# A change to a kernel

A Trainium2 kernel in Tile for eight cores. Each change is traced through the code before it is run; then its result is given, and at the end why.

## The inputs

From the reference program:

~~~python
D_MODEL = 1024
BATCH = 1
SEQ = 512
DEPTH = 2
MIX_WIDTH = D_MODEL
CONV_WIDTH = MIX_WIDTH // 2
ATT_WIDTH = MIX_WIDTH - CONV_WIDTH
HEAD_DIM = 64
N_ATT_HEADS = ATT_WIDTH // HEAD_DIM
N_CONV_GROUPS = CONV_WIDTH // HEAD_DIM
CONV_K = 3
N_MEM = 256
N_XHEADS = 4
XHEAD_DIM = D_MODEL // N_XHEADS
D_FF = 2816
Q_BLOCK = 128
EPS = 1e-6
IN_COLS = 3 * CONV_WIDTH + 3 * ATT_WIDTH + N_ATT_HEADS
SPLITS = [CONV_WIDTH, 2 * CONV_WIDTH, 3 * CONV_WIDTH,
          3 * CONV_WIDTH + ATT_WIDTH, 3 * CONV_WIDTH + 2 * ATT_WIDTH,
          3 * CONV_WIDTH + 3 * ATT_WIDTH]
N_A_LAYERS = DEPTH // 2
N_B_LAYERS = DEPTH - N_A_LAYERS
QB = 128
DA_HEAD_DIM = 64
DA_HEADS = D_MODEL // (2 * DA_HEAD_DIM)
DA_QK = DA_HEADS * 2 * DA_HEAD_DIM
DA_V = DA_HEADS * 2 * DA_HEAD_DIM
DA_IN = 2 * DA_QK + DA_V + DA_V
LAMBDA_INIT = tuple(0.8 - 0.6 * math.exp(-0.3 * l) for l in range(N_A_LAYERS))
SB_HEAD_DIM = 64
SB_HEADS = D_MODEL // SB_HEAD_DIM
SB_W = SB_HEADS * SB_HEAD_DIM
def setup_float32(seed=0):
    out = dict(first_inputs(seed))
    for name, value in second_inputs(seed + 1).items():
        if name != "x":
            out[name + "_2"] = value
    return out
def setup_float32(seed=0):
    import zlib
    import numpy as np
    out = dict(_drawn_inputs(seed))
    spreads = {}
    factors = {'g_xattn': 4.27,
     'a_norm_2': 3.448,
     'a_q_norm_2': 8.0,
     'a_k_norm_2': 6.895,
     'a_lq1_2': 3.239,
     'a_subln_2': 5.957,
     'kv_norm_2': 7.131,
     'b_norm_2': 7.203}
    for name, (base, spread) in spreads.items():
        noise = np.random.default_rng([zlib.crc32(name.encode()), seed]).standard_normal(out[name].shape)
        drawn = base * np.exp(spread * noise) if base else spread * noise
        out[name] = __import__('jax').numpy.asarray(drawn.astype(out[name].dtype))
    for name, factor in factors.items():
        out[name] = (out[name] * factor).astype(out[name].dtype)
    return out
def setup_inputs():
    return {k: jnp.asarray(v).astype(jnp.bfloat16) for k, v in setup_float32(0).items()}
~~~

## The kernel

This version passes the check below. Parts that the changes do not touch are left out, as marked.

~~~python
import heapq
import math
import numpy as np
import concourse.bass as bass
import concourse.tile as tile
from concourse import mybir
F32 = mybir.dt.float32
BF = mybir.dt.bfloat16
HF = mybir.dt.float16
ACT = mybir.ActivationFunctionType
ALU = mybir.AluOpType
AX = mybir.AxisListType
GROUPS = [list(range(8))]
ALLAX = ("core_a", "core_b", "hbm")
RB = 256
NB = 2
EPS = 1e-6
LI = 0.8 - 0.6 * math.exp(0.0)
NEG = -30000.0
PE = "pe"
def input_shard_spec():
    v2 = (None, ALLAX)
    c3 = (None, None, ALLAX)
    return {
        "x": c3,
        "g_ffn1": v2, "g_mix": v2, "g_xattn": v2, "g_ffn2": v2,
        "g_final": (ALLAX,), "a_norm_2": v2, "kv_norm_2": (ALLAX,), "b_norm_2": v2,
        "g_conv_out": v2, "g_att_out": v2, "b_f": v2, "w_conv": c3,
        "w_ffn1_down": c3, "w_ffn2_down": c3, "w_mix_out": c3, "w_xo": c3,
        "a_w_out_2": c3, "b_w_out_2": c3,
        "w_xq": (None, None, ("core_a", "core_b")),
    }
def _aliases():
    A = {"dgm0": ("y0", 1)}
    for b in "01":
        A.update({k + b: (t + b, n) for k, t, n in (
            ("dg0", "dg", 1), ("dg1", "mqT", 1), ("rby0", "rb", 1), ("rby1", "bs", 1), ("tmp", "cs", 1), ("xqT", "y", 1),
            ("sqb", "cs", 1), ("f", "sq", 1), ("fa", "th", 2), ("fin", "miney", 1))})
        A.update({"dsq%s0" % b: ("bs" + b, 1), "dsq%s1" % b: ("mqT" + b, 1)})
        A["rbo" + b] = ("dga%s1" % b, 1)
    return A
ALIASES = _aliases()
class Event:
    def __init__(self, n=1):
        self.n, self.t, self.waiters = n, 0, []
class Driver:
    def __init__(self):
        self.heap, self.seq, self.t, self.prev = [], 0, 0, None
        self.clk = {"pe": 0, "dve": 0, "act": 0, "pool": 0, "dma": 0}
    def op(self, eng, dur, hop=180):
        start = max(self.t - (120 if eng == self.prev else 0), self.clk[eng])
        self.prev = eng
        self.clk[eng] = start + dur
        self.t = start + dur + hop
    def push(self, t, gen, parent, prio):
        heapq.heappush(self.heap, (t, prio, self.seq, gen, parent))
        self.seq += 1
    def set(self, ev):
        ev.n -= 1
        ev.t = max(ev.t, self.t)
        if ev.n == 0:
            for one in ev.waiters:
                self.push(ev.t, *one)
            ev.waiters = []
    def run(self):
        while self.heap:
# ... lines 67 to 78 left out
            if isinstance(r, Event):
                if r.n <= 0:
                    self.push(max(t, r.t), gen, parent, prio)
                else:
                    r.waiters.append((gen, parent, prio))
            elif isinstance(r, list):
                p = [gen, t, len(r), parent]
                for g in r:
                    self.push(t, g, p, prio)
            elif isinstance(r, tuple):
                self.push(max(t, r[0]), gen, parent, prio)
            elif r is PE:
                self.push(t, self.at_pe(gen), parent, prio)
            else:
                self.push(t + r, gen, parent, prio)
    def at_pe(self, gen):
        while self.clk["pe"] > self.t + 50:
            yield (self.clk["pe"] - 40,)
        yield from gen
def _free(ap):
    n = 1
    for v in ap.shape[1:]:
        n *= v
    return n
class Timed:
    def __init__(self, eng, name, d):
        self.eng, self.name, self.d = eng, name, d
# ... lines 106 to 109 left out
        def call(*a, **k):
            aps = [v for v in list(a) + list(k.values()) if hasattr(v, "shape")]
            n = max([_free(v) for v in aps] or [1])
            dur = {"dve": 65 + 1.04 * n, "act": 100 + 0.82 * n, "pool": 660}[self.name]
            if attr == "tensor_tensor_scan":
                dur = 100 + 2.0 * n
            self.d.op(self.name, dur)
            return fn(*a, **k)
        return call
class TimedNC:
    def __init__(self, nc, d):
        self.nc = nc
        self.vector, self.scalar, self.gpsimd = Timed(nc.vector, "dve", d), Timed(nc.scalar, "act", d), Timed(nc.gpsimd, "pool", d)
        self.sync, self.tensor = nc.sync, nc.tensor
        self.inline_tensor = nc.inline_tensor
class Norm:
    def __init__(self):
        self.ready = Event()
class K:
    def __init__(self, tc, ins, outs):
        self.d = Driver()
        self.tc, self.nc, self.ins, self.outs = tc, TimedNC(tc.nc, self.d), ins, outs
        self.spid = self.nc.sync.partition_id()
        self.vpid = tc.nc.vector.partition_id()
        self.ppid = tc.nc.tensor.partition_id()
        self.ev = {}
        self.last_pe = None
        self.wt = {}
    def event(self, *key, n=1):
        if key not in self.ev:
            self.ev[key] = Event(n)
        return self.ev[key]
    def set(self, *key, n=1):
        self.d.set(self.event(*key, n=n))
    def mm(self, out, lhsT, rhs, start, stop):
        self.d.op("pe", max(_free(rhs) * 0.52 * (2 if rhs.dtype == F32 else 1), 35), 0 if not stop else 250)
        self.last_pe = self.nc.tensor.matmul(out, lhsT, rhs, start=start, stop=stop)
    def tr(self, out, in_, ident):
        self.d.op("pe", 70)
        self.last_pe = self.nc.tensor.transpose(out, in_, ident)
    def pools(self, es):
        tc = self.tc
        self.c = es.enter_context(tc.sbuf_pool(name="const", bufs=1))
        self.w = es.enter_context(tc.sbuf_pool(name="wts", bufs=1))
        self.s = es.enter_context(tc.sbuf_pool(name="work", bufs=1))
        self.g = es.enter_context(tc.sbuf_pool(name="gath", bufs=1))
        self.p = es.enter_context(tc.psum_pool(name="ps", bufs=1))
    def ps(self, shape, dt=F32, tag="mm", bufs=3):
        return self.p.tile(shape, dt, tag=tag, name=tag, bufs=bufs)
    def psS(self, dt=F32):
        return self.p.tile([128, 512], dt, tag="S", name="S", bufs=3)
    def st(self, shape, dt, tag, bufs=1):
        tag, bufs = ALIASES.get(tag, (tag, bufs))
        return self.s.tile(shape, dt, tag=tag, name=tag, bufs=bufs)
    def scr(self, b, i, off, n, dt=F32):
        size = 2 if dt != F32 else 4
        v = self.te[b][1 + i][:].rearrange("p r f -> p (r f)")
        return v[:, off // 4:(off + n * size + 3) // 4].bitcast(dt)[:, 0:n]
    def consts(self):
        nc, c, ins = self.nc, self.c, self.ins
        self.xr = c.tile([128, 4, 128], BF, name="xr")
# ... lines 171 to 181 left out
        self.id32 = c.tile([128, 128], F32, name="id32")
        nc.scalar.dma_start(out=self.id32[:], in_=eye_d[:])
        g1 = c.tile([128, 2], BF, name="g1")
        nc.scalar.dma_start(out=g1[:], in_=ins["g_ffn1"][:, :].rearrange("l p -> p l"))
        self.idb = c.tile([128, 128], BF, name="idb")
        self.idh = c.tile([128, 128], HF, name="idh")
        self.ones = c.tile([128, 128], F32, name="ones")
        self.half2 = c.tile([128, 2], F32, name="half2")
        self.mb = c.tile([128, 128], BF, name="mb")
        self.mbs = c.tile([128, 128], BF, name="mbs")
        self.tab = c.tile([128, 320], F32, name="tab")
        self.rope = self.tab[:, 256:320].rearrange("p (a b c) -> p a b c", a=4, b=2)
        self.nh = c.tile([128, 8], F32, name="nh")
        self.on1k = c.tile([128, 1], F32, name="on1k")
        self.zero = c.tile([128, 1], F32, name="zero")
        self.xT = [c.tile([128, RB], F32, name="xT%d" % b) for b in range(NB)]
        self.skT = c.tile([128, 512], HF, name="skT")
        self.svr = c.tile([128, 4, 128], HF, name="svr")
        self.gv = c.tile([128, 16], F32, name="gv")
# ... lines 201 to 207 left out
        self.mq = [c.tile([65, RB], F32, name="mq%d" % b) for b in range(NB)]
        for b in range(NB):
            nc.vector.memset(self.mq[b][64:65, :], 1.0)
        nc.vector.memset(self.ub[64:128, 0:2], 0.0)
        for b in range(NB):
            nc.vector.memset(self.tm[b][2][96:128, :], 0.0)
        nc.vector.tensor_copy(self.idb[:], self.id32[:])
        nc.vector.tensor_copy(self.gv[:, 0:2], g1[:])
        self.gi = {"g_ffn1": 0}
        self.d.t = 0
        for e in self.d.clk:
            self.d.clk[e] = 0
    def consts_late(self):
        nc = self.nc
        nc.sync.dma_start(out=self.tab[:], in_=self.tab_d[:])
    def gains(self):
        nc, c, ins = self.nc, self.c, self.ins
        self.gb = gb = c.tile([128, 16], BF, name="gb")
# ... lines 226 to 234 left out
        for n in ["a_norm_2", "b_norm_2"]:
            nc.sync.dma_start(out=gb[:, col:col + 1], in_=ins[n][:, :].rearrange("l p -> p l"))
            self.gi[n] = col
            col += 1
        nc.sync.dma_start(out=gb[0:64, col:col + 2], in_=ins["g_att_out"][:, :].rearrange("l p -> p l"))
        nc.sync.dma_start(out=gb[64:128, col:col + 2], in_=ins["g_conv_out"][:, :].rearrange("l p -> p l"))
        self.gi["g_y"] = col
        self.ncol = col + 2
        self.cwb = c.tile([128, 2, 3], BF, name="cwb")
        nc.sync.dma_start(out=self.cwb[64:128], in_=ins["w_conv"][:, :, :].rearrange("l k p -> p l k"))
        self.bfb = c.tile([1, 2], BF, name="bfb")
        nc.sync.dma_start(out=self.bfb[:], in_=ins["b_f"][:, :].rearrange("l o -> o l"))
        self.gmb = c.tile([128, 2, 8], BF, name="gmb")
        for l in range(2):
            nc.sync.dma_start(out=self.gmb[:, l, :], in_=ins["g_mem"][l, :].rearrange("(k p) -> p k", p=128))
        self.drow = c.tile([1, 512], BF, name="drow")
        for i, n in enumerate(["a_q_norm_2", "a_k_norm_2", "a_lq1_2", "a_lk1_2", "a_lq2_2", "a_lk2_2"]):
            nc.sync.dma_start(out=self.drow[:, i * 64:(i + 1) * 64], in_=ins[n][:, :])
        nc.sync.dma_start(out=self.drow[:, 384:512], in_=ins["a_subln_2"][:, :])
    def gains_cast(self):
        nc, c = self.nc, self.c
        nc.vector.tensor_copy(self.gv[:, 2:self.ncol], self.gb[:, 2:self.ncol])
        self.gfa = c.tile([128, 1], F32, name="gfa")
        nc.vector.tensor_mul(self.gfa[:], self.G("g_final"), self.G("a_norm_2"))
        self.cw = c.tile([128, 2, 3], F32, name="cw")
        nc.vector.tensor_copy(self.cw[64:128], self.cwb[64:128])
        self.bf = c.tile([1, 2], F32, name="bf")
        nc.vector.tensor_copy(self.bf[:], self.bfb[:])
        self.gm = c.tile([128, 2, 8], F32, name="gm")
        nc.vector.tensor_copy(self.gm[:], self.gmb[:])
        nc.vector.tensor_copy(self.idh[:], self.id32[:])
        nc.vector.tensor_copy(self.mb[:], self.tab[:, 0:128])
        nc.vector.tensor_copy(self.mbs[:], self.tab[:, 128:256])
    def da_consts(self):
        nc, c = self.nc, self.c
        r = self.st([1, 512], F32, "own0")[:]
        row = self.st([1, 400], F32, "own1")[:]
        nc.vector.tensor_copy(r, self.drow[:])
        nc.vector.memset(row, 0.0)
        nc.vector.tensor_scalar_mul(row[:, 0:64], r[:, 0:64], 0.125)
        nc.vector.tensor_scalar_mul(row[:, 64:128], r[:, 0:64], 0.125)
        nc.vector.tensor_copy(row[:, 128:192], r[:, 64:128])
        nc.vector.tensor_copy(row[:, 192:256], r[:, 64:128])
        nc.vector.tensor_scalar_mul(row[:, 256:384], r[:, 384:512], 0.5 * (1.0 - LI))
        nc.vector.tensor_mul(r[:, 0:64], r[:, 128:192], r[:, 192:256])
        nc.vector.tensor_mul(r[:, 64:128], r[:, 256:320], r[:, 320:384])
        sm = c.tile([1, 2], F32, name="lsm")
        nc.vector.tensor_reduce(sm[:], r[:, 0:128].rearrange("p (a b) -> p a b", a=2), axis=AX.X, op=ALU.add)
        nc.scalar.activation(sm[:], sm[:], ACT.Exp)
        nc.vector.scalar_tensor_tensor(row[:, 384:385], sm[:, 0:1], LI, sm[:, 1:2], op0=ALU.add, op1=ALU.subtract)
        yield PE
        ps = self.ps([128, 400])
        self.mm(ps[:], self.ones[0:1, :], row, True, True)
        self.dac = c.tile([128, 400], F32, name="dac")
        nc.vector.tensor_copy(self.dac[:], ps[:])
    def G(self, n, l=0):
        i = self.gi[n] + l
        return self.gv[:, i:i + 1]
    def buffers(self):
        g = self.g
        self.eh = [g.tile([128, 8, RB // 2], F32, name="eh%d" % b) for b in range(NB)]
        self.el = [g.tile([128, 8, RB // 2 + 4], F32, name="el%d" % b) for b in range(NB)]
        self.te = [[g.tile([128, 8, RB + 4], F32, name="te%d%d" % (b, k)) for k in range(3)] for b in range(NB)]
        self.tm = [[g.tile([128, RB], F32, name="tm%d%d" % (b, k)) for k in range(3)] for b in range(NB)]
        self.kT = g.tile([128, 512], F32, name="kT")
        self.vr = g.tile([128, 4, 64], F32, name="vr")
        self.ub = g.tile([128, 2 + 512], F32, name="ub")
        self.negc = g.tile([1, 512], F32, name="negc")
        self.nsem = 0
    def all_buffers(self):
        return [t[:] for t in self.eh + self.el + [t for ts in self.te for t in ts]]
    def allgather(self, out_ap, in_ap, pattern="R p f -> S p R f"):
        cc = self.cc
        r = cc.sems[self.nsem]
        self.nsem += 1
        inc = cc.remote_dma_broadcast_einops(out_ap, in_ap, remote_sem=r, repeat=pattern)
        cc.wait_inc(r, inc, acquire=[out_ap])
        d = self.d
        size = _free(in_ap) * (4 if in_ap.dtype == F32 else 2) * 1024
        d.clk["pool"] = max(d.t, d.clk["pool"]) + 150
        d.clk["dma"] = max(d.clk["pool"] + 500, d.clk["dma"]) + size * 2.9 / 1048.576
        return (d.clk["dma"] + 450,)
    def square(self, src, tag, scale=1.0):
        sq = self.st([128, RB], F32, tag)
        self.nc.scalar.activation(sq[:], src, ACT.Square, scale=scale)
        return sq
    def rstd(self, ms, k, tag, eps=False):
        rs = self.st([128, k], F32, "rs" + tag, 2)
        if eps:
            self.nc.vector.tensor_scalar_add(ms, ms, EPS)
        self.nc.gpsimd.tensor_tensor(rs[:], ms, self.nh[:, 0:k], op=ALU.pow)
        return rs
    def send_norm(self, b, gs, mode, final=False):
        print("EST", b, round(self.d.t), flush=True)
        return (yield from self.send_norm2(b, gs, mode, final))
    def send_norm2(self, b, gs, mode, final=False):
# ... lines 331 to 333 left out
        H = RB // 2
# ... lines 335 to 364 left out
        n = Norm()
        def norm():
            yield arr[-1]
            nc.vector.tensor_reduce(ss[:], el[:, :, H:H + ncol].rearrange("p r c -> p c r"), axis=AX.X, op=ALU.add)
            n.ss = ss
            n.rs = self.rstd(ss[:, 0:2], 2, str(b))
            yield 0
            dg = self.diag([n.rs[:, 0:1], n.rs[:, 1:2]], b)
            yield PE
            n.rb = self.bcast(dg, b)
            self.d.set(n.ready)
        self.d.push(self.d.t, norm(), None, b)
        return halves, arr, n
    def diag(self, cols, b, tag="dg"):
        dg = self.st([128, 2, 128], F32, tag + str(b), 1)
        for t in range(2):
            self.nc.vector.tensor_scalar_mul(dg[:, t, :], self.id32[:], cols[t])
        return dg
    def bcast(self, dg, b, tag="rb"):
        ps = self.ps([128, RB], tag="sm", bufs=2)
        self.mm(ps[:], self.ones[:], dg[:].rearrange("p a b -> p (a b)"), True, True)
        rb = self.st([128, RB], F32, tag + str(b), 1)
        self.nc.scalar.copy(rb[:], ps[:])
        return rb
    def x(self, b):
        return self.xT[b][:]
    def chunk(self, ps, pairs):
        n = len(pairs)
        for i, (a, r) in enumerate(pairs):
            self.mm(ps, a, r, i == 0, i == n - 1)
    def gate(self, dma):
        if self.last_pe is not None and self.d.t > 5000:
            self.tc.add_manual_dep(dma.ins, self.last_pe.ins.name, mybir.DependencyInfo(mybir.DependencyClass.Sync, mybir.DependencyReason.DATA), reason="weight pacing")
    def ld(self, out, in_):
        self.gate(self.nc.sync.dma_start(out=out, in_=in_))
        d = self.d
        run = in_.shape[-1] * 2
        size = in_.shape[0] * _free(in_) * 2 / 360 * (1 if run >= 512 else 2)
        d.clk["dma"] = max(d.t + 1000, d.clk["dma"]) + size
    def stream(self, items, bufs):
        for i, (key, t0, fn) in enumerate(items):
            if i >= bufs:
                yield self.event("done", items[i - bufs][0], n=2)
            if t0 > self.d.t:
                yield t0 - self.d.t
            yield from fn(key)
            self.set("w", key)
    def ld_gu(self, key):
        n, l = key[1:]
        gu = self.w.tile([128, 8, 2, 352], BF, tag="gu", name="gu", bufs=2)
        self.wt[key] = gu
        src = self.ins["w_%s_gu" % n][l].rearrange("(k p) (u c) -> p k u c", p=128, u=2)
        for u in range(2):
            for h in range(2):
                self.ld(gu[:, 4 * h:4 * h + 4, u, :], src[:, 4 * h:4 * h + 4, u, bass.ds(self.spid * 352, 352)])
                yield 1500
    def ld_dn(self, key):
        n, l = key[1:]
        dn = self.w.tile([128, 8, 3, 128], BF, tag="dn", name="dn", bufs=1)
        self.wt[key] = dn
        w = self.ins["w_%s_down" % n]
        for r in range(8):
            self.ld(dn[:, r, 0:2, :], w[l, r * 352:r * 352 + 256, :].rearrange("(p j) c -> p j c", j=2))
            if r % 3 == 2:
                yield 1000
        self.ld(dn[0:96, :, 2, :], w[l].rearrange("(r q) c -> q r c", r=8)[256:352, :, :])
        yield 1000
    def ld_wi(self, key):
        wi = self.w.tile([128, 8, 4, 128], BF, tag="gu", name="wi", bufs=2)
# ... lines 434 to 444 left out
    def ld_wo(self, key):
        wo = self.w.tile([128, 8, 128], BF, tag="wo", name="wo", bufs=2)
        self.wt[key] = wo
        if key[1] == "mix":
            w = self.ins["w_mix_out"][key[2]]
            self.ld(wo[64:128], w[0:512, :].rearrange("(r p) c -> p r c", p=64))
            self.ld(wo[0:64], w[512:1024, :].rearrange("(r p) c -> p r c", p=64))
        else:
            w = {"xo": "w_xo", "diff": "a_w_out_2", "sb": "b_w_out_2"}[key[1]]
            self.ld(wo[:], self.ins[w][key[2]].rearrange("(k p) c -> p k c", p=128))
        yield 1000
    def ld_wm(self, key):
        l = key[1]
        wm = self.w.tile([128, 8, 448], BF, tag="wm", name="wm", bufs=1)
        self.wt[key] = wm
        self.nc.vector.memset(wm[:, :, 256:320], 0.0)
        src = self.ins["w_mix_in"][l].rearrange("(k p) c -> p k c", p=128)
        for dst, off in ((0, 1536), (64, 512), (128, 2048), (192, 1024), (320, 0), (384, 2560)):
            self.ld(wm[:, :, dst:dst + 64], src[:, :, bass.ds(self.spid * 64 + off, 64)])
            yield 1800
        self.ld(wm[:, :, 256:257], src[:, :, bass.ds(self.spid + 3072, 1)])
        yield 500
    def ld_wq(self, key):
        wq = self.w.tile([128, 8, 256], BF, tag="wq", name="wq", bufs=1)
        self.wt[key] = wq
        self.ld(wq[:], self.ins["w_xq"][key[1]].rearrange("(k p) c -> p k c", p=128))
        yield 2000
    def ld_wkv(self, key):
        wk = self.w.tile([128, 8, 2, 256], BF, tag="wkv", name="wkv", bufs=1)
        self.wt[key] = wk
        src = self.ins["w_xkv"][key[1]].rearrange("(k p) (u c) -> p k u c", p=128, u=2)
        for u in range(2):
            self.ld(wk[:, :, u, :], src[:, :, u, bass.ds((self.spid // 2) * 256, 256)])
            yield 2500
    def load_x(self):
        nc, ins = self.nc, self.ins
        for b in range(NB):
            xt = self.xT[b]
            ps = self.ps([128, RB], BF)
            for t in range(2):
                self.tr(ps[:, t * 128:(t + 1) * 128], self.xr[:, 2 * b + t, :], self.idb[:])
            nc.vector.tensor_copy(xt[:], ps[:])
    def ffn(self, n, l, two, b):
        nc = self.nc
        kts = [(128, lambda k, u: gu[:, k, u, 0:256:2]), (128, lambda k, u: gu[:, k, u, 1:256:2]), (96, lambda k, u: gu[:, k, u, 256:352])]
        ph = 2 if two else 1
        dt = BF if two else HF
        ev, arr, nm = yield from self.send_norm(b, [self.G("g_" + n, l)], "hl" if two else "h")
        yield arr[0]
        yield self.event("w", ("gu", n, l))
        gu = self.wt["gu", n, l]
        tv, ta = [], []
        for kt, (m, wf) in enumerate(kts):
            tm32 = self.tm[b][kt][:, 0:ph * RB // 2]
            tm = tm32.bitcast(dt).rearrange("p (h f) -> p h f", h=ph)
            yield PE
            ps = self.ps([128, 2, RB])
            for u in range(2):
                for h in range(ph):
                    for k in range(8):
                        self.mm(ps[0:m, u, :], wf(k, u), ev[h][:, k, :], k == 0 and h == 0, k == 7 and h == ph - 1)
                    if two and not (u and h):
                        yield arr[h if kt == 0 else 0]
                        yield PE
            yield nm.ready
            rb = nm.rb
            gs = self.st([128, 2, RB], F32, "gs%d" % b, 2)
            nc.vector.tensor_mul(gs[0:m], ps[0:m], rb[0:m].unsqueeze(1).to_broadcast([m, 2, RB]))
            th = self.st([128, RB], F32, "th%d" % b, 2)
            nc.scalar.activation(th[0:m], gs[0:m, 0, :], ACT.Tanh, scale=0.5)
            yield 0
            nc.vector.scalar_tensor_tensor(th[0:m], th[0:m], 1.0, gs[0:m, 0, :], op0=ALU.add, op1=ALU.mult)
            if two:
                nc.vector.scalar_tensor_tensor(th[0:m], th[0:m], 0.5, gs[0:m, 1, :], op0=ALU.mult, op1=ALU.mult)
                yield 0
                nc.scalar.copy(tm[0:m, 0, :], th[0:m])
                yield 0
                nc.vector.tensor_sub(tm[0:m, 1, :], th[0:m], tm[0:m, 0, :])
            else:
                nc.vector.scalar_tensor_tensor(tm[0:m, 0, :], th[0:m], 0.5, gs[0:m, 1, :], op0=ALU.mult, op1=ALU.mult)
            te = self.te[b][kt][:, :, 0:ph * RB // 2]
            ta.append(self.allgather(te, tm32))
            tv.append(te.bitcast(dt))
        self.set("done", ("gu", n, l), n=2)
        yield ta[0]
        yield self.event("w", ("dn", n, l))
        dn = self.wt["dn", n, l]
        ps = self.ps([128, RB])
        for kt in range(3):
            m = kts[kt][0]
            yield ta[kt]
            yield PE
            for h in range(ph):
                for r in range(8):
                    self.mm(ps[:], dn[0:m, r, kt, :], tv[kt][0:m, r, h * RB:(h + 1) * RB], r == 0 and kt == 0 and h == 0, r == 7 and kt == 2 and h == ph - 1)
        nc.vector.scalar_tensor_tensor(self.x(b), ps[:], 0.5, self.x(b), op0=ALU.mult, op1=ALU.add)
        self.set("done", ("dn", n, l), n=2)
    def softmax(self, S, nk, tag, P):
        nc = self.nc
        nm = self.st([128, 1], F32, "nm" + tag, 2)
        nc.vector.tensor_reduce(nm[:], S, axis=AX.X, op=ALU.max, negate=True)
        yield 0
        den = self.st([128, 1], F32, "den" + tag, 2)
        nc.scalar.activation(P, S, ACT.Exp, bias=nm[:], accum_out=den[:])
        return den
    def recip(self, den, tag):
        rd = self.st([128, 1], F32, "rd" + tag, 2)
        self.nc.vector.reciprocal(rd[:], den[:])
        return rd
    def mix_att(self, l, b, t, qT, y):
        nc = self.nc
        q = 2 * b + t
        nk = (q + 1) * 128
        u = "%d%d" % (b, t)
        P = self.scr(b, 0, 2048 * t, nk)
        PT = self.scr(b, 0, 4096 + 2048 * t, nk)
        yield PE
        S = self.psS()
# ... lines 563 to 580 left out
    def mix(self, l, b):
# ... lines 582 to 585 left out
        wm = self.wt["wm", l]
        kT, ub, negc, cw = self.kT, self.ub, self.negc, self.cw
# ... lines 588 to 593 left out
        fready = Event()
        def forget():
            nc.vector.tensor_scalar(f[:], f[:], self.bf[:, l:l + 1], None, op0=ALU.add)
            a = self.st([1, RB], F32, "fa%d" % b)
            yield 0
            if b == 0:
                nc.scalar.preload_act_table_set("natural_log_exp_and_others")
            nc.scalar.activation(a[:], f[:], ACT.Abs)
            nc.scalar.activation(a[:], a[:], ACT.Exp, scale=-1.0)
            nc.scalar.activation(a[:], a[:], ACT.Ln, bias=1.0)
            yield 0
            nc.vector.scalar_tensor_tensor(f[:], f[:], 0.0, a[:], op0=ALU.min, op1=ALU.subtract)
            if b:
                yield self.event("mixk", l)
            nc.vector.tensor_tensor_scan(negc[:, c0:c0 + RB], self.ones[0:1, 0:1].to_broadcast([1, RB]), f[:],
                                         0.0 if b == 0 else negc[:, c0 - 1:c0], op0=ALU.mult, op1=ALU.subtract)
            nc.vector.tensor_copy(kT[64:65, c0:c0 + RB], negc[:, c0:c0 + RB])
            self.d.set(fready)
        for t in (2, 0, 1):
# ... lines 613 to 622 left out
            if t == 0:
                nc.vector.scalar_tensor_tensor(qT[0:64, :], ps[0:64, :], 0.125, rb[0:64, :], op0=ALU.mult, op1=ALU.mult)
                nc.vector.tensor_mul(cs[64:128], ps[64:128, :], rb[64:128, :])
            elif t == 1:
                nc.vector.tensor_mul(kT[0:64, c0:c0 + RB], ps[0:64, :], rb[0:64, :])
                nc.vector.tensor_mul(cs[64:128], ps[64:128, :], cs[64:128])
                nc.vector.tensor_mul(ub[64:128, 2 + c0:2 + c0 + RB], cs[64:128], rb[64:128, :])
            else:
                nc.vector.tensor_mul(f[:], ps[0:1, :], rb[0:1, :])
                self.d.push(self.d.t, forget(), None, b)
                nc.vector.tensor_mul(bs[64:128], ps[64:128, :], rb[64:128, :])
        yield PE
        ps = self.ps([128, 2, 64], tag="sm", bufs=2)
        for t in range(2):
            for h in range(2):
                for k in range(8):
                    self.mm(ps[:, t, :], ev[h][:, k, t * 128:(t + 1) * 128], wm[:, k, 384:448], k == 0 and h == 0, k == 7 and h == 1)
        for t in range(2):
            nc.vector.tensor_scalar_mul(self.vr[:, 2 * b + t, :], ps[:, t, :], rs[:, t:t + 1])
# ... lines 642 to 646 left out
        def conv():
            nc.vector.tensor_scalar_mul(y[64:128], ub[64:128, c0:c0 + RB], cw[64:128, l, 0:1])
            nc.vector.scalar_tensor_tensor(y[64:128], ub[64:128, c0 + 1:c0 + 1 + RB], cw[64:128, l, 1:2], y[64:128], op0=ALU.mult, op1=ALU.add)
            nc.vector.scalar_tensor_tensor(y[64:128], ub[64:128, c0 + 2:c0 + 2 + RB], cw[64:128, l, 2:3], y[64:128], op0=ALU.mult, op1=ALU.add)
            nc.vector.tensor_mul(y[64:128], y[64:128], bs[64:128])
            yield 0
        def wrap(t):
            yield from self.mix_att(l, b, t, qT, y)
# ... lines 655 to 690 left out
    def mem(self):
        nc = self.nc
        mr = self.st([128, 2, 1024], BF, "own1")
        self.ld(mr[:], self.ins["mem"][0].rearrange("(t p) f -> p t f", p=128))
        yield 0
        self.memT = self.c.tile([128, 8, 256], BF, name="memT")
        ss = self.st([128, 2], F32, "mss")
        scr = self.st([128, 1024], F32, "own0")
        for t in range(2):
            nc.scalar.activation(scr[:], mr[:, t, :], ACT.Square, accum_out=ss[:, t:t + 1], scale=1.0 / 32)
        for k in range(8):
            yield PE
            ps = self.ps([128, 256], BF)
            for t in range(2):
                self.tr(ps[:, t * 128:(t + 1) * 128], mr[:, t, k * 128:(k + 1) * 128], self.idb[:])
            nc.vector.tensor_copy(self.memT[:, k, :], ps[:])
        self.rsm = self.rstd(ss[:], 2, "mem", True)
        dg = self.diag([self.rsm[:, 0:1], self.rsm[:, 1:2]], 0, "dgm")
        yield 0
        self.rbm = self.bcast(dg, "m")
        yield 0
        yield from self.mem_kv(0)
        yield self.event("xd", 0, n=2)
        yield from self.mem_kv(1)
    def mem_kv(self, l):
        nc = self.nc
        yield self.event("w", ("wkv", l))
        wk = self.wt["wkv", l]
        mg = [self.st([128, 8, 256], BF, "own0"), self.st([128, 8, 256], BF, "own1")]
        for k in range(8):
            nc.scalar.activation(mg[0][:, k, :], self.memT[:, k, :], ACT.Copy, scale=self.gm[:, l, k:k + 1])
            nc.vector.scalar_tensor_tensor(mg[1][:, k, :], self.memT[:, k, :], self.gm[:, l, k:k + 1], mg[0][:, k, :], op0=ALU.mult, op1=ALU.subtract)
            yield 0
        kT = self.st([128, 2, 256], F32, "xkT")
        v = self.st([128, 2, 256], F32, "xv")
        for m in range(2):
            yield PE
            ps = self.ps([128, 256])
            for k in range(8):
                for h in range(2):
                    self.mm(ps[:], wk[:, k, 0, m * 128:(m + 1) * 128], mg[h][:, k, :], k == 0 and h == 0, k == 7 and h == 1)
            nc.vector.tensor_mul(kT[:, m, :], ps[:], self.rbm[:])
            yield 0
        for m in range(2):
            yield PE
            ps = self.ps([128, 256])
            for k in range(8):
                for h in range(2):
                    self.mm(ps[:], mg[h][:, k, m * 128:(m + 1) * 128], wk[:, k, 1, :], k == 0 and h == 0, k == 7 and h == 1)
            nc.vector.tensor_scalar_mul(v[:, m, :], ps[:], self.rsm[:, m:m + 1])
            yield 0
        self.xkv = (kT, v)
        self.set("done", ("wkv", l))
        self.set("xkv", l)
    def xattn(self, l, b):
        nc = self.nc
        u = "x%d" % b
        ev, arr, nm = yield from self.send_norm(b, [self.G("g_xattn", l)], "hl")
        yield arr[0]
        yield self.event("w", ("wq", l))
        yield self.event("xkv", l)
        wq = self.wt["wq", l]
        kT, v = self.xkv
        par = (self.ppid % 2) * 128
        yield PE
        ps = self.ps([128, 2, 128])
        for m in range(2):
            for h in range(2):
                for k in range(8):
                    self.mm(ps[:, m, :], wq[:, k, m * 128:(m + 1) * 128], ev[h][:, k, bass.ds(par, 128)], k == 0 and h == 0, k == 7 and h == 1)
                if m == 0 and h == 0:
                    yield arr[1]
                    yield PE
# ... lines 764 to 770 left out
        S = self.psS()
        for m in range(2):
            self.mm(S[:, 0:256], qT[:, m, :], kT[:, m, :], m == 0, m == 1)
        P = self.scr(b, 0, 0, 256)
        PT = self.scr(b, 0, 4096, 256)
# ... lines 776 to 793 left out
        nc.vector.tensor_sub(mine[:, 1], o[:], mine[:, 0])
        oe = self.te[b][0][:, :, 0:RB]
        arr = self.allgather(oe, m32[:, 0:RB])
        self.set("xd", l, n=2)
        yield arr
        yield self.event("w", ("wo", "xo", l))
        wo = self.wt["wo", "xo", l]
        oev = oe.bitcast(BF)
        yield PE
        ps = self.ps([128, RB])
        for hd in range(4):
            for m in range(2):
                for h in range(2):
# ... lines 807 to 809 left out
    def diff_att(self, b, t, z, mine):
        nc = self.nc
        q = 2 * b + t
        nk = (q + 1) * 128
        u = "%d%d" % (b, t)
        kT = self.kT
        def gate():
            th = self.st([128, 128], F32, "dth" + u)
            nc.scalar.activation(th[:], z[:, 384:512], ACT.Tanh, scale=0.5)
            yield 0
            nc.vector.scalar_tensor_tensor(th[:], th[:], 1.0, z[:, 384:512], op0=ALU.add, op1=ALU.mult)
            nc.vector.tensor_mul(th[:], th[:], self.dac[:, 256:384])
            nonlocal gth
            gth = th
# ... lines 824 to 852 left out
        nc.scalar.copy(qT[:], tp[:, 0, :])
        nc.vector.tensor_copy(kT[:, q * 128:(q + 1) * 128], tp[:, 1, :])
        yield 0
        self.set("dk", q)
        self.d.push(self.d.t + 1000, gate(), None, b)
        if q:
            yield self.event("dk", q - 1)
        Ps, dens = [], []
        for c in range(2):
            yield PE
            S = self.psS()
            self.mm(S[:, 0:nk], qT[c * 64:c * 64 + 64, :], kT[c * 64:c * 64 + 64, 0:nk], True, False)
            self.mm(S[:, nk - 128:nk], self.idb[:], self.mb[:], False, True)
            P = self.scr(b, t, 2048 * c, nk)
# ... lines 867 to 873 left out
        A = self.scr(b, t, 4096, nk, HF)
        nc.vector.scalar_tensor_tensor(A, Ps[0], r0[:], Ps[1], op0=ALU.mult, op1=ALU.subtract)
        yield PE
        at = self.psS(HF)
        for kb in range(q + 1):
            self.tr(at[:, kb * 128:(kb + 1) * 128], A[:, kb * 128:(kb + 1) * 128], self.idh[:])
        AT = self.scr(b, t, 5120, nk, HF)
# ... lines 881 to 897 left out
    def diff(self, b):
        nc = self.nc
        ev, arr, nm = yield from self.send_norm(b, [self.gfa[:]], "hl", final=True)
        m32 = self.st([128, RB + 4], F32, "miney%d" % b)
        mine = m32[:, 0:RB // 2].bitcast(HF)
        r12 = self.st([128, 2], F32, "r12%d" % b)
        scaled, kids = Event(), Event(2)
        def scales():
            yield nm.ready
            r1, ss = nm.rs, nm.ss
            s2 = self.st([128, 2], F32, "s2%d" % b)
            nc.vector.tensor_mul(s2[:], r1[:], r1[:])
            nc.vector.tensor_mul(s2[:], s2[:], ss[:, 2:4])
            r2 = self.rstd(s2[:], 2, "b%d" % b, True)
            yield 0
            nc.vector.tensor_mul(r12[:], r1[:], r2[:])
            self.d.set(scaled)
            nc.vector.scalar_tensor_tensor(self.x(b), self.x(b), self.G("g_final"), nm.rb[:], op0=ALU.mult, op1=ALU.mult)
        self.d.push(self.d.t, scales(), None, b)
        def kid(t, z):
            yield from self.diff_att(b, t, z, mine)
            self.d.set(kids)
        yield arr[0]
        yield self.event("w", ("gu", "diff", 0))
        wi = self.wt["gu", "diff", 0]
        for t in range(2):
            yield PE
            ps = self.ps([128, 512])
            for h in range(2):
                for k in range(8):
                    self.mm(ps[:], ev[h][:, k, t * 128:(t + 1) * 128], wi[:, k].rearrange("p u c -> p (u c)"), k == 0 and h == 0, k == 7 and h == 1)
                if h == 0:
                    yield arr[1]
                    yield PE
            yield scaled
            z = self.st([128, 512], F32, "gs%d" % b, 2)
            nc.scalar.activation(z[:], ps[:], ACT.Copy, scale=r12[:, t:t + 1])
            self.d.push(self.d.t, kid(t, z), None, b)
        self.set("done", ("gu", "diff", 0), n=2)
        yield kids
        oe = self.te[b][0][:, :, 0:RB // 2]
        arr = self.allgather(oe, m32[:, 0:RB // 2])
        oev = oe.bitcast(HF)
        yield arr
        yield self.event("w", ("wo", "diff", 0))
        wo = self.wt["wo", "diff", 0]
        yield PE
        ps = self.ps([128, RB])
        for k in range(8):
            self.mm(ps[:], wo[:, k, :], oev[:, k, :], k == 0, k == 7)
        nc.vector.tensor_add(self.x(b), self.x(b), ps[:])
        self.set("done", ("wo", "diff", 0), n=2)
    def sb_att(self, b, t, hd, qT, th, mine):
        nc = self.nc
        q = 2 * b + t
        nk = (q + 1) * 128
        lo, hi = hd * 64, hd * 64 + 64
        skT, svr = self.skT, self.svr
        if (b, t) == (1, 1):
            own = self.st([128, 1024], F32, "own%d" % hd)[:]
            nb = self.scr(1, hd, 4640, nk + 1)
            be, A, AT = own[:, 0:512], own[:, 512:768].bitcast(HF), own[:, 768:1024].bitcast(HF)
        else:
            i, off = {(0, 0, 0): (0, 0), (0, 0, 1): (0, 1600), (0, 1, 0): (0, 3200), (0, 1, 1): (1, 0),
                      (1, 0, 0): (0, 0), (1, 0, 1): (1, 0)}[b, t, hd]
            be = self.scr(b, i, off, nk)
            nb = self.scr(b, i, off + 4 * nk, nk + 1)
            A = self.scr(b, i, off + 8 * nk + 4, nk, HF)
            AT = self.scr(b, i, off + 10 * nk + 4, nk, HF)
        yield PE
        S = self.psS()
        self.mm(S[:, 0:nk], qT[lo:hi, t * 128:(t + 1) * 128], skT[lo:hi, 0:nk], True, False)
        self.mm(S[:, nk - 128:nk], self.idb[:], self.mbs[:], False, True)
        nc.scalar.activation(nb[:, 0:nk], S[:, 0:nk], ACT.Sigmoid, scale=-1.0)
        nc.scalar.activation(be, S[:, 0:nk], ACT.Sigmoid)
        yield 0
        nc.vector.memset(nb[:, nk:nk + 1], 1.0)
        nc.vector.tensor_tensor_scan(nb[:, 0:nk][:, ::-1], nb[:, 0:nk][:, ::-1], self.zero[:, 0:1].to_broadcast([128, nk]), 1.0, op0=ALU.mult, op1=ALU.add)
        nc.vector.tensor_mul(A, be, nb[:, 1:nk + 1])
        yield PE
        at = self.psS(HF)
        for kb in range(q + 1):
            self.tr(at[:, kb * 128:(kb + 1) * 128], A[:, kb * 128:(kb + 1) * 128], self.idh[:])
        nc.scalar.copy(AT, at[:, 0:nk])
        yield PE
        o = self.ps([128, 128], tag="sm", bufs=2)
# ... lines 984 to 1027 left out
        yield [self.sb_att(b, t, hd, qT, th, mine) for t in range(2) for hd in range(2)]
# ... lines 1029 to 1048 left out
    def late(self):
        self.consts_late()
        self.gains()
        yield 4000
        self.gains_cast()
        yield from self.da_consts()
    def block(self, b):
        for l in range(2):
            yield from self.ffn("ffn1", l, l == 0, b)
            yield from self.mix(l, b)
            yield from self.xattn(l, b)
            yield from self.ffn("ffn2", l, False, b)
        yield from self.diff(b)
        yield from self.sb(b)
    def build(self):
        d = self.d
        G = [("gu", "ffn1", 0), ("gu", "ffn2", 0), ("gu", "ffn1", 1), ("gu", "ffn2", 1), ("gu", "diff", 0), ("gu", "sb", 0)]
        d.push(0, self.stream([(k, t, self.ld_gu if i < 4 else self.ld_wi) for i, (k, t) in enumerate(zip(G, (0, 75000, 0, 0, 0, 0)))], 2), None, 3)
        for b in range(NB):
            d.push(2600, self.block(b), None, b)
        d.push(6000, self.stream([(("dn",) + k[1:], 0, self.ld_dn) for k in G[:4]], 1), None, 3)
        d.push(9000, self.late(), None, 3)
        d.push(20000, self.mem(), None, 3)
        d.push(24000, self.stream([(("wkv", l), 0, self.ld_wkv) for l in range(2)], 1), None, 3)
        self.event("done", ("wkv", 0), n=1)
        d.push(36000, self.stream([(("wm", l), 0, self.ld_wm) for l in range(2)], 1), None, 3)
        d.push(60000, self.stream([(("wo", s, l), 0, self.ld_wo) for s, l in (("mix", 0), ("xo", 0), ("mix", 1), ("xo", 1), ("diff", 0), ("sb", 0))], 2), None, 3)
        d.push(66000, self.stream([(("wq", l), 0, self.ld_wq) for l in range(2)], 1), None, 3)
        d.run()
def kernel(tc, ins, outs):
    from contextlib import ExitStack
    k = K(tc, ins, outs)
    E = mybir.EngineType
# ... lines 1082 to 1091 left out
~~~

## The check

Each version is built for the chip and then run in the instruction-level simulator with its race detector on. The run must end, and the outputs must be finite and agree with the reference within bounds. A version can fail by a data race, a semaphore race, a deadlock, NaN or inf, wrong values, a read of memory that it has not written, or a refusal by the build. The simulator fills memory that was never written with NaN and refuses most reads of bytes that still belong to an earlier tile. Tile gives a tile its slot at its first write; tiles of one tag take their slots in the order in which the code first writes them, while other ready work may be reordered; a deadlock over slots is found when the kernel is built. The race detector takes semaphore waits and drains, with what follows from them, as order. Queue order serves between TensorE's matmuls and transposes, except in the row-tile case below; on another engine it does not order a compute instruction's write after an earlier compute instruction's read, whatever the distance. It also counts as data races, when nothing orders them, two engines on one PSUM bank and 32-partition quadrant, reads included; two matmuls from different row tiles of one tiling mode into one bank and quadrant; and two Pool instructions in which different Q7 cores both read or both write the same 16 partitions, the cores being counted from each operand's start partition. A wait on an engine's compute instruction covers its earlier compute instructions. Most reads of SBUF or PSUM bytes last written under another tensor's name are refused, padding included.

## Change 1, to the kernel above

~~~diff
--- before.py
+++ after.py
@@ -18,6 +18,7 @@
 LI = 0.8 - 0.6 * math.exp(0.0)
 NEG = -30000.0
 PE = "pe"
+PRIO = (1, 1)
 def input_shard_spec():
     v2 = (None, ALLAX)
     c3 = (None, None, ALLAX)
@@ -87,6 +88,8 @@
                     self.push(t, g, p, prio)
             elif isinstance(r, tuple):
                 self.push(max(t, r[0]), gen, parent, prio)
+            elif isinstance(r, str) and r != PE:
+                self.push(t, gen, parent, int(r))
             elif r is PE:
                 self.push(t, self.at_pe(gen), parent, prio)
             else:
@@ -135,6 +138,8 @@
         self.ev = {}
         self.last_pe = None
         self.wt = {}
+        self.pr = [0, 1]
+        self.xkv = {}
     def event(self, *key, n=1):
         if key not in self.ev:
             self.ev[key] = Event(n)
@@ -183,6 +188,9 @@
         nc.scalar.dma_start(out=self.id32[:], in_=eye_d[:])
         g1 = c.tile([128, 2], BF, name="g1")
         nc.scalar.dma_start(out=g1[:], in_=ins["g_ffn1"][:, :].rearrange("l p -> p l"))
+        self.gmb = c.tile([128, 2, 8], BF, name="gmb")
+        for l in range(2):
+            nc.scalar.dma_start(out=self.gmb[:, l, :], in_=ins["g_mem"][l, :].rearrange("(k p) -> p k", p=128))
         self.idb = c.tile([128, 128], BF, name="idb")
         self.idh = c.tile([128, 128], HF, name="idh")
         self.ones = c.tile([128, 128], F32, name="ones")
@@ -213,6 +221,8 @@
             nc.vector.memset(self.tm[b][2][96:128, :], 0.0)
         nc.vector.tensor_copy(self.idb[:], self.id32[:])
         nc.vector.tensor_copy(self.gv[:, 0:2], g1[:])
+        self.gm = c.tile([128, 2, 8], F32, name="gm")
+        nc.vector.tensor_copy(self.gm[:], self.gmb[:])
         self.gi = {"g_ffn1": 0}
         self.d.t = 0
         for e in self.d.clk:
@@ -244,9 +254,6 @@
         nc.sync.dma_start(out=self.cwb[64:128], in_=ins["w_conv"][:, :, :].rearrange("l k p -> p l k"))
         self.bfb = c.tile([1, 2], BF, name="bfb")
         nc.sync.dma_start(out=self.bfb[:], in_=ins["b_f"][:, :].rearrange("l o -> o l"))
-        self.gmb = c.tile([128, 2, 8], BF, name="gmb")
-        for l in range(2):
-            nc.sync.dma_start(out=self.gmb[:, l, :], in_=ins["g_mem"][l, :].rearrange("(k p) -> p k", p=128))
         self.drow = c.tile([1, 512], BF, name="drow")
         for i, n in enumerate(["a_q_norm_2", "a_k_norm_2", "a_lq1_2", "a_lk1_2", "a_lq2_2", "a_lk2_2"]):
             nc.sync.dma_start(out=self.drow[:, i * 64:(i + 1) * 64], in_=ins[n][:, :])
@@ -260,15 +267,13 @@
         nc.vector.tensor_copy(self.cw[64:128], self.cwb[64:128])
         self.bf = c.tile([1, 2], F32, name="bf")
         nc.vector.tensor_copy(self.bf[:], self.bfb[:])
-        self.gm = c.tile([128, 2, 8], F32, name="gm")
-        nc.vector.tensor_copy(self.gm[:], self.gmb[:])
         nc.vector.tensor_copy(self.idh[:], self.id32[:])
         nc.vector.tensor_copy(self.mb[:], self.tab[:, 0:128])
         nc.vector.tensor_copy(self.mbs[:], self.tab[:, 128:256])
     def da_consts(self):
         nc, c = self.nc, self.c
-        r = self.st([1, 512], F32, "own0")[:]
-        row = self.st([1, 400], F32, "own1")[:]
+        r = self.kT[0:1, :]
+        row = self.ub[0:1, 0:400]
         nc.vector.tensor_copy(r, self.drow[:])
         nc.vector.memset(row, 0.0)
         nc.vector.tensor_scalar_mul(row[:, 0:64], r[:, 0:64], 0.125)
@@ -373,7 +378,7 @@
             yield PE
             n.rb = self.bcast(dg, b)
             self.d.set(n.ready)
-        self.d.push(self.d.t, norm(), None, b)
+        self.d.push(self.d.t, norm(), None, self.pr[b])
         return halves, arr, n
     def diag(self, cols, b, tag="dg"):
         dg = self.st([128, 2, 128], F32, tag + str(b), 1)
@@ -472,6 +477,8 @@
     def ld_wkv(self, key):
         wk = self.w.tile([128, 8, 2, 256], BF, tag="wkv", name="wkv", bufs=1)
         self.wt[key] = wk
+        if key[1]:
+            yield 30000
         src = self.ins["w_xkv"][key[1]].rearrange("(k p) (u c) -> p k u c", p=128, u=2)
         for u in range(2):
             self.ld(wk[:, :, u, :], src[:, :, u, bass.ds((self.spid // 2) * 256, 256)])
@@ -629,7 +636,7 @@
                 nc.vector.tensor_mul(ub[64:128, 2 + c0:2 + c0 + RB], cs[64:128], rb[64:128, :])
             else:
                 nc.vector.tensor_mul(f[:], ps[0:1, :], rb[0:1, :])
-                self.d.push(self.d.t, forget(), None, b)
+                self.d.push(self.d.t, forget(), None, self.pr[b])
                 nc.vector.tensor_mul(bs[64:128], ps[64:128, :], rb[64:128, :])
         yield PE
         ps = self.ps([128, 2, 64], tag="sm", bufs=2)
@@ -692,7 +699,7 @@
         nc = self.nc
         mr = self.st([128, 2, 1024], BF, "own1")
         self.ld(mr[:], self.ins["mem"][0].rearrange("(t p) f -> p t f", p=128))
-        yield 0
+        yield 3500
         self.memT = self.c.tile([128, 8, 256], BF, name="memT")
         ss = self.st([128, 2], F32, "mss")
         scr = self.st([128, 1024], F32, "own0")
@@ -710,7 +717,7 @@
         self.rbm = self.bcast(dg, "m")
         yield 0
         yield from self.mem_kv(0)
-        yield self.event("xd", 0, n=2)
+        yield self.event("done", ("wm", 0), n=2)
         yield from self.mem_kv(1)
     def mem_kv(self, l):
         nc = self.nc
@@ -721,8 +728,8 @@
             nc.scalar.activation(mg[0][:, k, :], self.memT[:, k, :], ACT.Copy, scale=self.gm[:, l, k:k + 1])
             nc.vector.scalar_tensor_tensor(mg[1][:, k, :], self.memT[:, k, :], self.gm[:, l, k:k + 1], mg[0][:, k, :], op0=ALU.mult, op1=ALU.subtract)
             yield 0
-        kT = self.st([128, 2, 256], F32, "xkT")
-        v = self.st([128, 2, 256], F32, "xv")
+        kT = self.st([128, 2, 256], F32, "xkT%d" % l)
+        v = self.st([128, 2, 256], F32, "xv%d" % l)
         for m in range(2):
             yield PE
             ps = self.ps([128, 256])
@@ -739,7 +746,7 @@
                     self.mm(ps[:], mg[h][:, k, m * 128:(m + 1) * 128], wk[:, k, 1, :], k == 0 and h == 0, k == 7 and h == 1)
             nc.vector.tensor_scalar_mul(v[:, m, :], ps[:], self.rsm[:, m:m + 1])
             yield 0
-        self.xkv = (kT, v)
+        self.xkv[l] = (kT, v)
         self.set("done", ("wkv", l))
         self.set("xkv", l)
     def xattn(self, l, b):
@@ -750,7 +757,7 @@
         yield self.event("w", ("wq", l))
         yield self.event("xkv", l)
         wq = self.wt["wq", l]
-        kT, v = self.xkv
+        kT, v = self.xkv[l]
         par = (self.ppid % 2) * 128
         yield PE
         ps = self.ps([128, 2, 128])
@@ -794,7 +801,6 @@
         nc.vector.tensor_sub(mine[:, 1], o[:], mine[:, 0])
         oe = self.te[b][0][:, :, 0:RB]
         arr = self.allgather(oe, m32[:, 0:RB])
-        self.set("xd", l, n=2)
         yield arr
         yield self.event("w", ("wo", "xo", l))
         wo = self.wt["wo", "xo", l]
@@ -854,7 +860,7 @@
         nc.vector.tensor_copy(kT[:, q * 128:(q + 1) * 128], tp[:, 1, :])
         yield 0
         self.set("dk", q)
-        self.d.push(self.d.t + 1000, gate(), None, b)
+        self.d.push(self.d.t + 1000, gate(), None, self.pr[b])
         if q:
             yield self.event("dk", q - 1)
         Ps, dens = [], []
@@ -913,7 +919,7 @@
             nc.vector.tensor_mul(r12[:], r1[:], r2[:])
             self.d.set(scaled)
             nc.vector.scalar_tensor_tensor(self.x(b), self.x(b), self.G("g_final"), nm.rb[:], op0=ALU.mult, op1=ALU.mult)
-        self.d.push(self.d.t, scales(), None, b)
+        self.d.push(self.d.t, scales(), None, self.pr[b])
         def kid(t, z):
             yield from self.diff_att(b, t, z, mine)
             self.d.set(kids)
@@ -932,7 +938,7 @@
             yield scaled
             z = self.st([128, 512], F32, "gs%d" % b, 2)
             nc.scalar.activation(z[:], ps[:], ACT.Copy, scale=r12[:, t:t + 1])
-            self.d.push(self.d.t, kid(t, z), None, b)
+            self.d.push(self.d.t, kid(t, z), None, self.pr[b])
         self.set("done", ("gu", "diff", 0), n=2)
         yield kids
         oe = self.te[b][0][:, :, 0:RB // 2]
@@ -953,27 +959,21 @@
         nk = (q + 1) * 128
         lo, hi = hd * 64, hd * 64 + 64
         skT, svr = self.skT, self.svr
-        if (b, t) == (1, 1):
-            own = self.st([128, 1024], F32, "own%d" % hd)[:]
-            nb = self.scr(1, hd, 4640, nk + 1)
-            be, A, AT = own[:, 0:512], own[:, 512:768].bitcast(HF), own[:, 768:1024].bitcast(HF)
-        else:
-            i, off = {(0, 0, 0): (0, 0), (0, 0, 1): (0, 1600), (0, 1, 0): (0, 3200), (0, 1, 1): (1, 0),
-                      (1, 0, 0): (0, 0), (1, 0, 1): (1, 0)}[b, t, hd]
-            be = self.scr(b, i, off, nk)
-            nb = self.scr(b, i, off + 4 * nk, nk + 1)
-            A = self.scr(b, i, off + 8 * nk + 4, nk, HF)
-            AT = self.scr(b, i, off + 10 * nk + 4, nk, HF)
+        i = 4 * hd + 2 * b + t
+        off = (0, 1600, 4800, 0, 0, 1600, 4800, 0)[i]
+        buf, which = ((0, 0), (0, 0), (0, 0), (0, 1), (1, 0), (1, 0), (1, 0), (1, 1))[i]
+        nb = self.scr(buf, which, off, nk + 1)
+        A = self.scr(buf, which, off + 4 * nk + 4, nk, HF)
+        AT = self.scr(buf, which, off + 6 * nk + 4, nk, HF)
         yield PE
         S = self.psS()
         self.mm(S[:, 0:nk], qT[lo:hi, t * 128:(t + 1) * 128], skT[lo:hi, 0:nk], True, False)
         self.mm(S[:, nk - 128:nk], self.idb[:], self.mbs[:], False, True)
         nc.scalar.activation(nb[:, 0:nk], S[:, 0:nk], ACT.Sigmoid, scale=-1.0)
-        nc.scalar.activation(be, S[:, 0:nk], ACT.Sigmoid)
         yield 0
         nc.vector.memset(nb[:, nk:nk + 1], 1.0)
         nc.vector.tensor_tensor_scan(nb[:, 0:nk][:, ::-1], nb[:, 0:nk][:, ::-1], self.zero[:, 0:1].to_broadcast([128, nk]), 1.0, op0=ALU.mult, op1=ALU.add)
-        nc.vector.tensor_mul(A, be, nb[:, 1:nk + 1])
+        nc.vector.tensor_sub(A, nb[:, 1:nk + 1], nb[:, 0:nk])
         yield PE
         at = self.psS(HF)
         for kb in range(q + 1):
@@ -1058,18 +1058,20 @@
             yield from self.mix(l, b)
             yield from self.xattn(l, b)
             yield from self.ffn("ffn2", l, False, b)
+        self.pr[b] = PRIO[b]
+        yield str(PRIO[b])
         yield from self.diff(b)
         yield from self.sb(b)
     def build(self):
         d = self.d
         G = [("gu", "ffn1", 0), ("gu", "ffn2", 0), ("gu", "ffn1", 1), ("gu", "ffn2", 1), ("gu", "diff", 0), ("gu", "sb", 0)]
-        d.push(0, self.stream([(k, t, self.ld_gu if i < 4 else self.ld_wi) for i, (k, t) in enumerate(zip(G, (0, 75000, 0, 0, 0, 0)))], 2), None, 3)
+        d.push(0, self.stream([(k, t, self.ld_gu if i < 4 else self.ld_wi) for i, (k, t) in enumerate(zip(G, (4500, 75000, 0, 0, 0, 0)))], 2), None, 3)
         for b in range(NB):
-            d.push(2600, self.block(b), None, b)
-        d.push(6000, self.stream([(("dn",) + k[1:], 0, self.ld_dn) for k in G[:4]], 1), None, 3)
+            d.push(2600, self.block(b), None, self.pr[b])
+        d.push(14000, self.stream([(("dn",) + k[1:], 0, self.ld_dn) for k in G[:4]], 1), None, 3)
         d.push(9000, self.late(), None, 3)
-        d.push(20000, self.mem(), None, 3)
-        d.push(24000, self.stream([(("wkv", l), 0, self.ld_wkv) for l in range(2)], 1), None, 3)
+        d.push(0, self.mem(), None, 3)
+        d.push(100, self.stream([(("wkv", l), 0, self.ld_wkv) for l in range(2)], 1), None, 3)
         self.event("done", ("wkv", 0), n=1)
         d.push(36000, self.stream([(("wm", l), 0, self.ld_wm) for l in range(2)], 1), None, 3)
         d.push(60000, self.stream([(("wo", s, l), 0, self.ld_wo) for s, l in (("mix", 0), ("xo", 0), ("mix", 1), ("xo", 1), ("diff", 0), ("sb", 0))], 2), None, 3)
~~~

### Trace

1. Hunks in order.
- `PRIO`, the new `isinstance(r, str) and r != PE` branch and `self.pr`: emission scheduling only; `xkv` becomes a dict by layer.
- `gmb` and `gm` move from `gains`/`gains_cast` into `consts`; the loads go to the ACT queue.
- `da_consts` takes `r` from `kT[0:1, :]` and `row` from `ub[0:1, 0:400]`, not from tags own0/own1.
- Helper pushes use `self.pr[b]`.
- `ld_wkv` waits 30000 for layer 1; `mem` waits 3500 after its load.
- `mem` waits on done wm 0 where it waited on xd 0; the xd set goes away.
- xkT and xv get a tag per layer.
- `sb_att`: new scratch placement over `te[0]` and `te[1]`; `be` removed; `A` is a subtraction.
- `block` yields a priority; `build` shifts start times.

2. Driver branch. `yield str(PRIO[b])` yields "1". It is no Event, list or tuple; it differs from "pe", so the push has prio 1 at the same time. `yield PE` gives "pe", skips the new branch and reaches `r is PE`. The part of `run` at lines 67 to 78 is left out; nothing printed conflicts with the branch.

3. `gm`. Is it written before `mem_kv(0)` reads it, now that `mem` is pushed at 0? The DMA to `gmb` and the copy to `gm` are emitted in `consts`, which also makes `idb`, used by the same `mem`. `memT`, `rsm` and `rbm` are made in `mem` itself. `nh`, read by `rstd`, is declared in `consts`; its writer is not in the printed lines, but the blocks need it for the first norm as well. Nothing that `mem` reads comes from `late`: `gm` was the only such value, and it has moved.

4. `da_consts`. `r` is [1,512] at partition 0 of `kT`, filled by `tensor_copy(r, self.drow[:])`, whose 512 columns are loaded (6 × 64 plus 128). `row` is columns 0 to 399 of `ub` partition 0; `memset(row, 0.0)` covers them all. Both matmul operands start at partition 0, K = 1, and the output is 400 fp32 = 1600 bytes, inside one bank. The two-input Vector ops all start in quadrant 0.
   Can `mix` overwrite `row` across `yield PE`? The printed `ub` writes are `ub[64:128, ...]`, so no. `mix` does write `kT[0:64]`, but `r` is last read before that yield. `mix` also needs wm, whose stream starts at 36000, while `late` resumes near 13000. Tile orders the later `kT` writes after these reads.

5. own0/own1. `mr` takes own1 and `scr` takes own0; the transposes read `mr` before `mem_kv(0)` allocates `mg`. The printed users outside `mem` are gone, so tag order is mr/scr, mg of layer 0, mg of layer 1. Each slot's last reader is emitted before the next first write.

6. Events. Does anything still wait on the removed xd? Only `mem` did, and it now waits on `("done", ("wm", 0))` with n=2. The wm stream with bufs 1 creates the same event with n=2 for its second item. The set in `mix` is in left-out lines; the second wm load depends on it already. Layer 1 then writes xkT1 and xv1, so layer-0 readers in `xattn` keep xkT0 and xv0 through `self.xkv[l]`; the old need for xd goes with the shared tag. The `("done", ("wkv", 0))` event is created with n=1 before `d.run()`, so the one set in `mem_kv` releases it.

7. PSUM slots with earlier `mem`. Could a fourth open "mm" tile block the PE queue? An ffn block may hold one `ps` across `yield arr` and `yield nm.ready`: two blocks, two open tiles. In `mem` and `da_consts` the tile is created, written and read with no yield in between, so they share the third slot in turn. No cycle follows. `dgm0` aliases y0; its reader `bcast` is emitted long before `mix`.

8. Weight pacing. `gate` adds a dependency on an already emitted PE instruction, so edges point backwards in emission order. gu at 4500 and dn at 14000 only delay the ffn, which waits on "w".

9. `sb_att` sizes. `te` holds 8 × 260 × 4 = 8320 bytes per partition. One job needs 4(nk+1) + 2nk + 2nk = 8nk + 4.
- nk=128 at 0: nb to 516, A to 772, AT to 1028.
- nk=256 at 1600: nb to 2628, A to 3140, AT to 3652.
- nk=384 at 4800: nb to 6340, A to 7108, AT to 7876.
- nk=512 at 0 of `te[hd][2]`: ends at 4100.
   All start on 4 bytes, none overlap, and all stay below 8320.

10. `sb_att` arithmetic. After the scan nb[j] = (1 − s_j)·nb[j+1], so nb[j+1] − nb[j] = s_j·nb[j+1], the old product. For masked columns sigmoid(−S) is 1 and the difference is 0. Rounding is about 2^-24 of values at most 1, below fp16 steps that matter. `nb[:, nk]` is set by the memset before the subtraction.

11. Cross-block scratch. The index is now by head: block 0 with hd 1 writes `te[1][1]` bytes 0 to 1028 and 1600 to 3652. Can block 1 still need them? The last two earlier users matter.
   First, ffn2 of layer 1 receives `te[1][1]`. The sb weights are item 5 of the gu stream with bufs 2, so they wait for done of ("ffn2", 1) from both blocks, then load for microseconds. Block 0 itself runs a whole diff phase meanwhile.
   Second, `diff_att(1, 0)` keeps its P tiles at 0 to 1536 and 2048 to 3584 of `te[1][1]`. No event orders block 0's `sb_att` after it; only Driver time does.

12. Estimate. After its diff attention, block 0 needs a gather (about 2.6 us), eight wo matmuls (about 1.1), a norm with gathers (about 5) and projections (several us) before `sb_att`: roughly 14 us. Block 1's t=0 projection queues behind block 0's, a lag under about 9 us, and its P tiles are consumed at `scalar_tensor_tensor(A, Ps[0], ...)`, well before its end. The priorities are now equal, so block 1 is not starved. The t=1 job of block 1 sits in `te[1][2]`, which block 0 does not touch. The order appears to hold, but by margin. Once emission order is right, Tile supplies the waits.

13. The other direction: block 1 hd 0 uses `te[0][1]` from 4800 and `te[0][2]`, after block 0's diff, since it needs block 0's `skT`; block 0's own sb regions end at 3652. Printed remote writes after ffn2 go to `te[b][0]`, which `scr` never reaches.

14. Space. Growth is 2 × 2048 bytes for xkT1 and xv1. The work pool's total cannot be formed from the printed lines.

15. Weighing. No certain fault was met. The riskiest new access is block 0's hd 1 scratch in `te[1][1]` against `diff_att(1, 0)`; it is closed by the gather and norm chain in front of `yield [self.sb_att(b, t, hd, qT, th, mine) ...]`, a margin of time. If that failed, the result would be wrong values. The forecast is a pass.

Verdict before the run: it passes the check (chance of passing: 74 in 100).

### Result

The version passed the check.

## Why change 1 passed

A near version deadlocked:

~~~text
concourse.bass_interp.DeadlockException: Deadlock detected!
Tile own1_324 (needed by I-326, InstMemset from kernel.py::120) is waiting for a slot of tag 'own1' (without tag= or offset=, a tile's tag is its name) of pool 'work' (bufs=1); all of that tag's slots are held by own1_190.
If the tiles on a line above must be live at the same time, raise bufs= for their tag or give some of them another tag.
Core 0, ins I-327, InstTensorScalarPtr from kernel.py::120 deadlocked waiting for instruction I-326, InstMemset from kernel.py::120 to complete in instruction I-327
[cut]
~~~

From that version to this one:

~~~diff
--- before.py
+++ after.py
@@ -273,6 +273,6 @@
     def da_consts(self):
         nc, c = self.nc, self.c
-        r = self.st([1, 512], F32, "own0")[:]
-        row = self.st([1, 400], F32, "own1")[:]
+        r = self.kT[0:1, :]
+        row = self.ub[0:1, 0:400]
         nc.vector.tensor_copy(r, self.drow[:])
         nc.vector.memset(row, 0.0)
~~~

The place most easily broken is the own1 slot, which has one buffer. `mem` now starts at 0 instead of 20000, and its `mr` and later `mg` hold own1 across many yields. `late` is still pushed at 9000 and resumes at about 13000, possibly in the middle of `mem`. What keeps this right is `row = self.ub[0:1, 0:400]` (with `r = self.kT[0:1, :]`): `da_consts` takes no slot of `work` for them, so `mr`, `mg` of layer 0 and `mg` of layer 1 follow each other inside one generator, each read for the last time before the next first write.

The near version has `row = self.st([1, 400], F32, "own1")[:]`. Its message names a memset waiting for own1 while own1_190 holds the only slot, and a later Vector instruction stuck behind it. The memset is likely `nc.vector.memset(row, 0.0)`. The holder is likely `mr` or layer 0's `mg[1]`; the message does not say which. Its remaining uses are likely emitted after the memset and depend on Vector work queued behind it, so the slot is never freed.

Slot order following code order is the check's stated rule. The earlier kernel was likely protected by `d.push(20000, self.mem(), None, 3)`, which put `da_consts` first.

On a chip. No chip run of this version is shown, and a pass in the simulator leaves that open.

The trace in hindsight. The forecast was right. Step 5 decided it: with `da_consts` off own0 and own1, the printed users form one sequence inside `mem`. Step 4 checked the new homes correctly: partition 0 of `ub` and `kT`, clear of the printed `ub[64:128, ...]` writes, with `r` last read before the yield.

The byte sums of steps 9 and 11 recount: ends at 1028, 3652, 7876 and 4100, and P tiles to 1536 and 3584.

Steps 3 and 6 leaned on left-out lines (the writer of `nh`, the set in `mix`). Steps 11 and 12 rested on a time estimate for `te[1][1]`; the pass settles that doubt for this build only.

To carry over. When a generator that holds a single-buffer tag across yields is started earlier, list every other generator using that tag and check whether its first write can now be emitted between the holder's first and last accesses.
